# A change to a kernel

A Trainium2 kernel in raw Bass. Each change is traced through the code before it is run; then its result is given, and at the end why.

## The inputs

From the reference program:

~~~python
D_MODEL = 1024
BATCH = 1
SEQ = 512
DEPTH = 1
CHUNK = 64
Q_BLOCK = 128
FOX_HEADS = 8
FOX_HEAD_DIM = 64
FOX_WIDTH = FOX_HEADS * FOX_HEAD_DIM
GLA_HEADS = 4
GLA_KEY_DIM = 128
GLA_VAL_DIM = 256
GLA_QK_WIDTH = GLA_HEADS * GLA_KEY_DIM
GLA_V_WIDTH = GLA_HEADS * GLA_VAL_DIM
GLA_GATE_RANK = 16
GLA_GATE_TEMP = 16.0
GLA_NORM_EPS = 1e-5
PEER_HEADS = 8
PEER_N_KEYS = 128
PEER_N_EXPERTS = PEER_N_KEYS * PEER_N_KEYS
PEER_QUERY_DIM = 256
PEER_HALF = PEER_QUERY_DIM // 2
PEER_TOPK = 16
PEER_TOKEN_BLOCK = 128
ALPHA = (2.0 * DEPTH) ** 0.25
BETA = (8.0 * DEPTH) ** -0.25
LN_EPS = 1e-5
IN_SPLIT_SIZES = (FOX_WIDTH, FOX_WIDTH, FOX_WIDTH, FOX_HEADS,
                  GLA_QK_WIDTH, GLA_QK_WIDTH, GLA_V_WIDTH, GLA_V_WIDTH, GLA_GATE_RANK,
                  D_MODEL, D_MODEL)
IN_WIDTH = sum(IN_SPLIT_SIZES)
IN_SPLIT_POINTS = tuple(int(v) for v in np.cumsum(IN_SPLIT_SIZES)[:-1])
kernel_name = "hybrid_fox_gla_peer_block"
_drawn_inputs = setup_inputs
def setup_inputs(seed: int = 0) -> dict:
    key = jax.random.key(seed)
    ks = jax.random.split(key, 17)
    f32 = jnp.float32
    nrm = lambda k, shape: jax.random.normal(k, shape, f32)
    L = DEPTH
    return {
        "x": nrm(ks[0], (BATCH, SEQ, D_MODEL)),
        "w_in": nrm(ks[1], (L, D_MODEL, IN_WIDTH)) * D_MODEL ** -0.5,
        "fox_f_bias": 3.0 + 0.5 * nrm(ks[2], (L, FOX_HEADS)),
        "gla_gate_up": nrm(ks[3], (L, GLA_GATE_RANK, GLA_QK_WIDTH)) * GLA_GATE_RANK ** -0.5,
        "gla_gate_bias": 0.1 * nrm(ks[4], (L, GLA_QK_WIDTH)),
        "gla_norm_gain": 1.0 + 0.02 * nrm(ks[5], (L, GLA_HEADS, GLA_VAL_DIM)),
        "w_out_fox": nrm(ks[6], (L, FOX_WIDTH, D_MODEL)) * FOX_WIDTH ** -0.5,
        "w_out_gla": nrm(ks[7], (L, GLA_V_WIDTH, D_MODEL)) * GLA_V_WIDTH ** -0.5,
        "w_out": nrm(ks[8], (L, D_MODEL, D_MODEL)) * (D_MODEL ** -0.5 * BETA),
        "ln1_gain": 1.0 + 0.02 * nrm(ks[9], (L, D_MODEL)),
        "ln1_bias": 0.02 * nrm(ks[10], (L, D_MODEL)),
        "peer_w_query": nrm(ks[11], (L, D_MODEL, PEER_HEADS, PEER_QUERY_DIM)) * D_MODEL ** -0.5,
        "peer_sub_keys": nrm(ks[12], (L, PEER_HEADS, 2, PEER_N_KEYS, PEER_HALF)) * PEER_HALF ** -0.5,
        "peer_expert_u": nrm(ks[13], (L, PEER_N_EXPERTS, D_MODEL)) * D_MODEL ** -0.5,
        "peer_expert_v": nrm(ks[14], (L, PEER_N_EXPERTS, D_MODEL)) * BETA,
        "ln2_gain": 1.0 + 0.02 * nrm(ks[15], (L, D_MODEL)),
        "ln2_bias": 0.02 * nrm(ks[16], (L, D_MODEL)),
    }
def setup_inputs(seed=0):
    import zlib
    import numpy as np
    out = dict(_drawn_inputs(seed))
    spreads = {}
    factors = {'gla_norm_gain': 3.729, 'ln2_gain': 2.862, 'ln2_bias': 2.858}
    for name, (base, spread) in spreads.items():
        noise = np.random.default_rng([zlib.crc32(name.encode()), seed]).standard_normal(out[name].shape)
        drawn = base * np.exp(spread * noise) if base else spread * noise
        out[name] = __import__('jax').numpy.asarray(drawn.astype(out[name].dtype))
    for name, factor in factors.items():
        out[name] = (out[name] * factor).astype(out[name].dtype)
    return out
~~~

## The kernel

This version passes the check below. Parts that the changes do not touch are left out, as marked.

~~~python
from contextlib import ExitStack
import concourse.bass as bass
from concourse import mybir
ALU = mybir.AluOpType
ACT = mybir.ActivationFunctionType
AX = mybir.AxisListType
F32 = mybir.dt.float32
F32R = mybir.dt.float32r
BF16 = mybir.dt.bfloat16
U32 = mybir.dt.uint32
P = 128
D = 1024
S = 512
KC = D // P
TB = S // P
CHUNK = 64
NCH = S // CHUNK
FH, FD = 8, 64
GH, GK, GV = 4, 128, 256
GRANK = 16
SMALL = 32 + GRANK
GATE_TEMP = 16.0
PH = 8
NKEY = 128
TOPK = 16
HP = 2 * PH
ALPHA = 2.0 ** 0.25
EPS = 1e-5
NEG = -1e30
NEG_REPLACE = -3.0e38
QW = 1024
RING = 8
STAGE = 4
UNIT = 4
NUNIT = NKEY // UNIT
KIB = 1024
NPICK = PH * TOPK
ND = S - P
DENSE = TB - 1
HEAD_PICKS = TOPK
FILLS = 32
FIRST_FILL = 10
WT = 6
UNITS_HELD = 3
GATHER = 8
TILE_US = 5.44
Q_LATE = 4
Q_SOON = 3
POOL_TILES = 14
FIRST_BEST_US = 11.5
EXP_AT = {6: 0, 19: 1, 33: 2, 48: 3}
Q_SLOTS = 8
SC_SLOTS = 4
WIDE, NARROW = 4, 4
NCAND = WIDE * TOPK + (TOPK - WIDE) * NARROW
CHUNK_PICKS = 8
FIRST_PICK = 6
LAST_PICK = 122
LN_FIRST = 123
TAIL_TILES = 5
WARM = 3
FIRST_BESIDE, BESIDE, FIRST_SCATTER = 10, 2, 14
EARLY_CELLS, PAIR_CELLS, LATE_CELLS = 155, 216, 13
PAIR_FIRST, PAIRS = 56, 32
PAIR_END = PAIR_FIRST + 2 * PAIRS
COMBINE_AT = PAIR_FIRST - 4
HALF = S // 2
HK = KC // 2
def picks_by(v):
    return max(0, min(NPICK, (v - FIRST_PICK + 1) * NPICK // (LAST_PICK - FIRST_PICK + 1)))
def tile_due(cell):
    first = BESIDE * (POOL_TILES - FIRST_BESIDE)
    if cell < EARLY_CELLS:
        return FIRST_SCATTER + max(0, cell - first) * (PAIR_FIRST - FIRST_SCATTER) // (EARLY_CELLS - first)
    return PAIR_END + (cell - EARLY_CELLS - PAIR_CELLS) * 3 // LATE_CELLS
def product_due(cell):
    return (cell - EARLY_CELLS) * 7 * PAIRS // PAIR_CELLS + 1
def product_at(q, part):
    if part <= 1:
        return part if q == 0 else 7 * q - 1 + part
    order = 7 * q + (3, 2, 4, 5).index(part) + 2 if part < 6 else 7 * q + 8
    return order - 2 if part == 6 and q == PAIRS - 1 else order
def on_vector(tile):
    return tile >= POOL_TILES
def build(nc, xT, x, mix_stream, fox_stream, small_w, fox_f_bias, gate_up, gate_bias, gla_gain,
          ln1_gain, ln1_bias, ln2_gain, ln2_bias, keysT, expert_uT, expert_v, out):
    gate_dram = nc.dram_tensor("gate_scratch", [NKEY, P, ND], F32, kind="Internal").ap()
    act_dram = nc.dram_tensor("activation_scratch", [NKEY, P, S], F32, kind="Internal").ap()
    with ExitStack() as ctx:
        origin = (nc.sbuf_base + 127) // 128 * 128
        ctx.enter_context(nc.sbuf_tensor("arena", [P, (411 * KIB // 2 + 128) // 4], F32))
        def at(name, shape, dt, kib):
            return nc.alloc_sbuf_tensor_at(name, shape, dt, offset=origin + int(kib * KIB))
        stage = at("stage", [P, STAGE, QW], F32, 0)
        w_hi = at("w_hi", [P, RING, QW], F32R, 16)
        w_lo = at("w_lo", [P, RING, QW], F32R, 48)
        x_hi = at("x_hi", [P, KC, S], F32R, 80)
        x_lo = at("x_lo", [P, KC, S], F32R, 96)
        Q = 112
# ... lines 100 to 142 left out
        scat_gate = at("scat_gate", [P, DENSE, NPICK], F32, Q + 77.5)
# ... lines 144 to 155 left out
        E = Q + 80
# ... lines 157 to 202 left out
        bank = [ctx.enter_context(nc.psum_tensor(f"bank{i}", [P, 512], F32)) for i in range(8)]
# ... lines 204 to 206 left out
        def sem(name):
            return ctx.enter_context(nc.semaphore(name))
        landed = [sem(f"landed{i}") for i in range(STAGE)]
        hi_done, split_done, quarter_used = sem("hi_done"), sem("split_done"), sem("quarter_used")
        const_made, pool_step = sem("const_made"), sem("pool_step")
        xt_in = [sem(f"xt_in{i}") for i in range(5)]
        small_in, gate_up_in, bias_in, gla_gain_in, gain_in = sem("small_in"), sem("gate_up_in"), sem("bias_in"), sem("gla_gain_in"), sem("gain_in")
        xt_hi, xt_split = sem("xt_hi"), sem("xt_split")
        sel_made, sel_ready = sem("sel_made"), sem("sel_ready")
        small_done, glr_ready, ff_ready, cum_ready = sem("small_done"), sem("glr_ready"), sem("ff_ready"), sem("cum_ready")
        aux_done, proj_evac = sem("aux_done"), sem("proj_evac")
        la_ready, kdec_ready = sem("la_ready"), sem("kdec_ready")
        warm_made = sem("warm_made")
        ind_made, tot_turned, etot_ready = sem("ind_made"), sem("tot_turned"), sem("etot_ready")
        z_parts, later_ready, la_hi_done, la_split = sem("z_parts"), sem("later_ready"), sem("la_hi_done"), sem("la_split")
        fill_done, fill_evac = sem("fill_done"), sem("fill_evac")
        fox_logits, fox_max, fox_exp, fox_norm = sem("fox_logits"), sem("fox_max"), sem("fox_exp"), sem("fox_norm")
        fox_turned, fox_pT, fox_pv, fox_hi, fox_split = sem("fox_turned"), sem("fox_pT"), sem("fox_pv"), sem("fox_hi"), sem("fox_split")
        kv_done, state_done, o_read, o_evac = sem("kv_done"), sem("state_done"), sem("o_read"), sem("o_evac")
        rms_sqrt, silu_ready, o_gated = sem("rms_sqrt"), sem("silu_ready"), sem("o_gated")
        wout_done = sem("wout_done")
        oT_done, oT_hi, oT_split = sem("oT_done"), sem("oT_hi"), sem("oT_split")
        sig_ready, merged, m_hi_done, m_split = sem("sig_ready"), sem("merged"), sem("m_hi_done"), sem("m_split")
        x_in, ln_var, ln_sqrt, x1_ready, acc_ready = sem("x_in"), sem("ln_var"), sem("ln_sqrt"), sem("x1_ready"), sem("acc_ready")
        x1T_done, x1T_hi, x1T_split = sem("x1T_done"), sem("x1T_hi"), sem("x1T_split")
        q_evac, keys_in = sem("q_evac"), sem("keys_in")
        q_part, q_tokens, q_turned = sem("q_part"), sem("q_tokens"), sem("q_turned")
        sc_done, sc_evac, first_done = sem("sc_done"), sem("sc_evac"), sem("first_done")
        best_ready, gate_exp, eidx_ready = sem("best_ready"), sem("gate_exp"), sem("eidx_ready")
        zeros_made, zero_filled, scat_ready = sem("zeros_made"), sem("zero_filled"), sem("scat_ready")
        scattered = [sem(f"scattered{b}") for b in range(DENSE)]
        gathered = [sem(f"gathered{i}") for i in range(GATHER)]
        act_got = [sem(f"act_got{i}") for i in range(NPICK // CHUNK_PICKS)]
        picked, value_split = sem("picked"), sem("value_split")
        act_written = [sem("act_written_a"), sem("act_written_b")]
        gates_in = [sem(f"gates_in{i}") for i in range(UNITS_HELD)]
        act_in = [sem(f"act_in{i}") for i in range(UNITS_HELD)]
        gelu_done, wt_mul, wt_hi_done, wt_done = sem("gelu_done"), sem("wt_mul"), sem("wt_hi_done"), sem("wt_done")
        ffn_done = sem("ffn_done")
        ln2_in, ln2_var, ln2_sqrt, y_ready, y_out = sem("ln2_in"), sem("ln2_var"), sem("ln2_sqrt"), sem("y_ready"), sem("y_out")
        act_step, dve_step = sem("act_step"), sem("dve_step")
        mix_made, mix_rounded, mix_split = sem("mix_made"), sem("mix_rounded"), sem("mix_split")
        sum_made, part_hi, part_done = sem("sum_made"), sem("part_hi"), sem("part_done")
        prod_done, kept_done, joined = sem("prod_done"), sem("kept_done"), sem("joined")
        n_proj = 9 * 4
        first_merge = n_proj
        first_wout = first_merge + 4 * KC
        first_query = first_wout + 8
        first_expert = first_query + HP
        first_value = first_expert + NKEY
        HEADS = [(0, h) for h in range(4)]
        for b in range(DENSE):
            for h in range(4):
                HEADS += [(b, h + 4)] + [(b + 1, h)] * (b + 1 < DENSE)
        CELLS = [(b, h, k) for b, h in HEADS for k in range(h * HEAD_PICKS, (h + 1) * HEAD_PICKS)]
        X_PIECES = [0, 1, 2, 4, 6, 8]
        PT_UNITS = ["fq", "fk", "z", "fv", "sfx", "tot"]
        AUX = ["z", "sfx", "tot"]
        FILL = [("gk", r) for r in range(TB)] + [("gq", r) for r in range(TB)]
        FILL += [(name, r) for name in ("gv0", "gv1", "gg0", "gg1") for r in range(TB)]
        FILL_LAG = 2
        STREAMED = ["fq", "fk", "fv", "gk", "gq", "gv0", "gv1", "gg0", "gg1"]
        first_fill = 4 * STREAMED.index("gk")
        def fill_quarters_used(halves):
            used = 0
            for h in range(halves):
                name, r = FILL[h // 2]
                if name == "gq":
                    used += h % 2
                elif r == TB - 1:
                    used += 2
            return used
        def wait_fill(eng, p):
            name, r = FILL[p]
            if name == "gq":
                eng.wait_ge(quarter_used, first_fill + 4 + r + 1)
            elif r == TB - 1:
                eng.wait_ge(quarter_used, 4 * STREAMED.index(name) + 4)
            else:
                eng.wait_ge(fill_done, sum(q != "gq" and rr < TB - 1 for q, rr in FILL[:p + 1]))
        def fox_at(i):
            c, j = divmod(i, 2 * TB)
            return 2 * c + j % 2, j // 2
        q_bank = [bank[c] for c in range(Q_LATE)] + [bank[4 + c % 2] for c in range(Q_LATE, HP)]
        score_bank = [bank[5 if c == 0 else (6, 1, 2, 3)[c % 4]] for c in range(HP)]
        def score_event(c):
            return c + 1 if c < Q_LATE else c + 2
        def wait_product(eng, name, r):
            if name in AUX:
                eng.wait_ge(aux_done, 4 * AUX.index(name) + r + 1)
            else:
                by_column = name in ("fq", "fk", "gq")
                eng.wait_ge(quarter_used, 4 * STREAMED.index(name) + (r + 1 if by_column else 4))
        def wait_split(eng, n):
            tile = n - first_expert
            if PAIR_FIRST <= tile < PAIR_END:
                eng.wait_ge(part_done, 7 * ((tile - PAIR_FIRST) // 2 + 1))
            elif on_vector(tile):
                eng.wait_ge(value_split, sum(on_vector(k) and not PAIR_FIRST <= k < PAIR_END for k in range(tile + 1)))
            else:
                eng.wait_ge(split_done, n + 1 - sum(on_vector(k) for k in range(tile + 1)))
        def part_slot(q, part):
            group = ((first_expert + PAIR_FIRST) // 4 + q) % 2
            slot = 4 * group + part // 2
            return slot, slice(part % 2 * 512, part % 2 * 512 + 512)
# ... lines 312 to 314 left out
            def load(n, src, width=QW):
                if n >= STAGE:
                    wait_split(sp, n - STAGE)
                sp.dma_start(stage[:, n % STAGE, 0:width], src).then_inc(landed[n % STAGE], 16)
            def load_x(j):
                k = slice(X_PIECES[j], X_PIECES[j + 1])
                sp.dma_start(xT_raw[:, k, :], xT[:, k, :]).then_inc(xt_in[j], 16)
            def zero_fill(f):
                if f == 0:
                    sp.wait_ge(zeros_made, 1)
                u = NKEY * ND // P // FILLS
                cells = gate_dram.rearrange("i j t -> (i j t)").rearrange("(p n c) -> p n c", p=P, c=P)
                sp.dma_start(cells[:, u * f:u * f + u, :],
                             zeros[:].unsqueeze(1).broadcast_to([P, u, P])).then_inc(zero_filled, 16)
# ... lines 329 to 356 left out
        def _(pool):
            steps = [0]
            def step(ins):
                steps[0] += 1
                ins.then_inc(pool_step, 1)
                pool.wait_ge(pool_step, steps[0])
            step(nc.gpsimd.memset(ident[:], 0.0))
            step(nc.gpsimd.memset(ident_b[:], 0.0))
# ... lines 365 to 385 left out
            def split_low(n, slot, width):
                pool.wait_ge(hi_done, n + 1)
                nc.gpsimd.tensor_tensor(w_lo[:, slot, 0:width], stage[:, slot % STAGE, 0:width],
                                        w_hi[:, slot, 0:width], ALU.subtract).then_inc(split_done, 1)
            def make_head_sel():
                step(nc.gpsimd.memset(head_sel_raw[:], 0.0))
                for q in range(4):
                    ins = nc.gpsimd.affine_select(out=head_sel_raw[:], in_=head_sel_raw[:], compare_op=ALU.not_equal,
                                                  fill=-1.0, base=-32 * q, pattern=[[-1, FH], [0, P]], channel_multiplier=1)
                    if q < 3:
                        step(ins)
                ins.then_inc(sel_made, 1)
            for n in range(1, first_expert):
                if n == 1:
                    pool.wait_ge(split_done, 1)
                    pool.wait_ge(xt_split, KC)
                if n == 6:
                    make_head_sel()
                if n == first_query:
                    pool.wait_ge(x1_ready, TB - 1)
                fox = first_merge <= n < first_wout and (n - first_merge) % 4 == 3
                split_low(n, n % RING, 512 if fox else QW)
            acts = act_dram.rearrange("i j (t o) -> (i j t) o", o=1)
            rows = expert_v.rearrange("e p c -> (e p) c")
            def gather_act(k):
                nc.gpsimd.indirect_dma_start(out=weight[:, k:k + 1], out_offset=None, in_=acts,
                                             in_offset=bass.IndirectOffsetOnAxis(ap=aidx[:, k:k + 1], axis=0)
                                             ).then_inc(act_got[k // CHUNK_PICKS], 16)
            def gather_row(k):
                if k >= GATHER:
                    pool.wait_ge(picked, 2 * (k - GATHER + 1))
                nc.gpsimd.indirect_dma_start(out=gat[:, k % GATHER, :], out_offset=None, in_=rows,
                                             in_offset=bass.IndirectOffsetOnAxis(ap=eidx[:, k:k + 1], axis=0)
                                             ).then_inc(gathered[k % GATHER], 16)
            gate_cells = gate_dram.rearrange("i j (t o) -> (i j t) o", o=1)
            def scatter(cell):
                b, h, k = CELLS[cell]
                if k % HEAD_PICKS == 0:
                    pool.wait_ge(scat_ready, PH * b + h + 1)
                    if h >= 1:
                        pool.wait_ge(scattered[b], 16 * HEAD_PICKS * h)
                nc.gpsimd.indirect_dma_start(out=gate_cells,
                                             out_offset=bass.IndirectOffsetOnAxis(ap=scat_idx[:, b, k:k + 1], axis=0),
                                             in_=scat_gate[:, b, k:k + 1], in_offset=None).then_inc(scattered[b], 16)
            sent = 0
            for tile in range(POOL_TILES):
                split_low(first_expert + tile, (first_expert + tile) % RING, QW)
                if tile == FIRST_BESIDE:
                    pool.wait_ge(zero_filled, 16 * FILLS)
                if tile >= FIRST_BESIDE:
                    for _ in range(BESIDE):
                        scatter(sent)
                        sent += 1
            for cell in range(sent, NPICK * DENSE):
                if EARLY_CELLS <= cell < EARLY_CELLS + PAIR_CELLS:
                    pool.wait_ge(prod_done, product_due(cell))
                elif tile_due(cell) > tile_due(cell - 1):
                    pool.wait_ge(quarter_used, first_expert + tile_due(cell))
                scatter(cell)
            pool.wait_ge(eidx_ready, 1)
            pool.wait_ge(quarter_used, first_value)
            for k in range(4):
                gather_row(k)
            for parity in range(2):
                pool.wait_ge(act_written[parity], 16 * NKEY // 2)
            for k in range(CHUNK_PICKS):
                gather_act(k)
            acts_due = CHUNK_PICKS
            for k in range(4, NPICK):
                gather_row(k)
                while acts_due < min(NPICK, 2 * k, k + 2 * CHUNK_PICKS):
                    gather_act(acts_due)
                    acts_due += 1
        @block.tensor
        def _(pe):
            mm, tr = nc.tensor.matmul, nc.tensor.transpose
            def mm3(dst, l_hi, l_lo, r_hi, r_lo, first, last, used_before=0):
                ins = mm(dst, l_lo, r_hi, start=first, stop=False)
                if used_before:
                    ins.then_inc(quarter_used, used_before)
                mm(dst, l_hi, r_lo, start=False, stop=False)
                return mm(dst, l_hi, r_hi, start=False, stop=last)
            quarter = [0]
            def columns(dst, a_hi, a_lo, kc=KC):
                n = quarter[0]
                pe.wait_ge(split_done, n + 1)
                s = n % RING
                for k in range(kc):
                    c = slice(k * P, (k + 1) * P)
                    ins = mm3(dst, w_hi[:, s, c], w_lo[:, s, c], a_hi[:, k, :], a_lo[:, k, :], k == 0, k == kc - 1)
                quarter[0] += 1
                return ins.then_inc(quarter_used, 1)
            def rows(dsts, a_hi, a_lo):
                for q in range(4):
# ... lines 480 to 482 left out
                    for kk in range(2):
                        k = 2 * q + kk
                        c = slice(kk * 512, kk * 512 + 512)
                        for t in range(TB):
                            r = slice(t * P, (t + 1) * P)
                            ins = mm3(dsts[t][:], a_hi[:, k, r], a_lo[:, k, r], w_hi[:, s, c], w_lo[:, s, c],
                                      k == 0, k == KC - 1)
                    ins.then_inc(quarter_used, 1)
                    quarter[0] += 1
                return ins
# ... lines 493 to 500 left out
            for k in range(KC):
                pe.wait_ge(xt_split, k + 1)
                w = slice(k * P, (k + 1) * P)
                ins = mm3(bank[0][:], w_hi[:, 0, w], w_lo[:, 0, w], x_hi[:, k, :], x_lo[:, k, :], k == 0, k == KC - 1)
            ins.then_inc(quarter_used, 1)
            quarter[0] += 1
            for k in range(3, KC):
# ... lines 508 to 540 left out
            NS = FH * TB
            assert 8 * TB == NS
            pe.wait_ge(proj_evac, 4 * PT_UNITS.index("sfx") + 3)
            def fill(i, quarters=range(4)):
# ... lines 545 to 556 left out
                for k in [4 * half + q for q in quarters]:
                    if name == "gq":
# ... lines 559 to 564 left out
                        if k == KC - 1:
                            ins.then_inc(quarter_used, 1)
                    else:
                        n = 4 * STREAMED.index(name) + k // 2
# ... lines 569 to 573 left out
                        if r == TB - 1 and k % 2 == 1:
                            ins.then_inc(quarter_used, 1)
                        elif r < TB - 1 and k == KC - 1:
                            ins.then_inc(fill_done, 1)
            def logits(i):
                h, qb = fox_at(i)
                c, w = h // 2, (qb + 1) * P
                pair = [(fox_bank[a], slice(64 * a, 64 * a + 64), h + a) for a in range(2)]
                for L, r, head in pair:
                    mm(L[:, 0:w], fqT[r, c, qb * P:w], fkT[r, c, 0:w], start=True, stop=False)
                for L, r, head in pair:
                    mm(L[:, 0:w], head_sel[r, head, :], cum_parts[r, 0:w], start=False, stop=False)
                for L, r, head in pair:
                    mm(L[:, qb * P:w], ident_b[:], mask_b[:], start=False, stop=True).then_inc(fox_logits, 1)
            def turn_probs(s):
                h, qb = fox_at(s)
                pe.wait_ge(fox_norm, s + 1)
                if s >= 2:
                    pe.wait_ge(fox_pT, s - 1)
                for kb in range(qb + 1):
                    ins = tr(bank[3 + s % 2][:, kb * P:(kb + 1) * P], probs[:, s % 4, kb * P:(kb + 1) * P], ident[:])
                ins.then_inc(fox_turned, 1)
# ... lines 596 to 609 left out
            for i in range(0, NS + 4, 2):
# ... lines 611 to 624 left out
                if i == 2:
                    pe.wait_ge(proj_evac, 4 * len(PT_UNITS))
                    for h in range(GH):
                        ins = tr(bank[6][:, NCH * h:NCH * h + NCH], tot_rows[:, h * GK:(h + 1) * GK], ident[0:NCH, 0:NCH])
# ... lines 629 to 680 left out
            def turn_x1(t):
                pe.wait_ge(x1_ready, t + 1)
                for half in range(2):
                    for j in range(4):
                        k = 4 * half + j
                        ins = tr(bank[2 * t + half][:, j * P:(j + 1) * P], x1[:, t, k * P:(k + 1) * P], ident[:])
                    ins.then_inc(x1T_done, 1)
            def out_part(t, half, k):
                n = first_wout + 4 * half + k // 2
                r, c = slice(t * P, (t + 1) * P), slice(k % 2 * 512, k % 2 * 512 + 512)
                return mm3(bank[2 * t + half][:], m_hi[:, k, r], m_lo_parts[k // 4][:, k % 4, r],
                           w_hi[:, n % RING, c], w_lo[:, n % RING, c], k == 0, k == KC - 1)
# ... lines 693 to 701 left out
            for t in range(1, TB):
                for half in range(2):
                    for k in range(KC):
# ... lines 705 to 707 left out
                        if t == TB - 1 and k % 2 == 1:
                            ins.then_inc(quarter_used, 1)
                        elif k == KC - 1:
                            ins.then_inc(wout_done, 1)
            quarter[0] += 8
            def key_scores(c, blocks):
                ts = range(TB) if blocks is None else range(blocks)
                for t in ts:
                    ins = mm(score_bank[c][:, t * P:(t + 1) * P], qT[:, c % Q_SLOTS, t * P:(t + 1) * P], keys[:, c, :],
                             start=True, stop=True)
                ins.then_inc(sc_done, 1)
# ... lines 719 to 736 left out
            for k in range(KC):
                w = slice(k * P, (k + 1) * P)
                ins = mm3(bank[7][:, 0:Q_LATE * P], x_hi[:, k, late], x_lo[:, k, late], w_hi[:, slots, w], w_lo[:, slots, w],
                          k == 0, k == KC - 1)
            ins.then_inc(quarter_used, Q_LATE)
            quarter[0] += Q_LATE
            for c in range(Q_LATE, HP):
# ... lines 744 to 768 left out
            def score_tile(tile):
                n = first_expert + tile
                s = n % RING
                wait_split(pe, n)
                if tile >= 2:
                    pe.wait_ge(gelu_done, tile - 1)
                for c in range(KC):
                    w = slice(c * P, (c + 1) * P)
                    ins = mm3(bank[tile % 2][:], w_hi[:, s, w], w_lo[:, s, w], x_hi[:, c, :], x_lo[:, c, :],
                              c == 0, c == KC - 1, 2 if tile == PAIR_END and c == 0 else 0)
                ins.then_inc(quarter_used, 1)
            low, high = slice(0, HALF), slice(HALF, S)
            moving = [(x_hi[:, 0:HK, low], x_lo[:, 0:HK, low]), (mix_hi[0], mix_lo[0]), (x_hi[:, HK:KC, low], x_lo[:, HK:KC, low]),
# ... lines 782 to 784 left out
            def product(q, part, dst, opens):
# ... lines 786 to 788 left out
                for k in range(HK):
                    c = slice(half.start + k * P, half.start + (k + 1) * P)
                    for w, m in ((w_lo, b_hi), (w_hi, b_lo), (w_hi, b_hi)):
# ... lines 792 to 794 left out
                        if part == 3 and q >= 1 and k == 0 and w is w_lo:
                            ins.then_inc(quarter_used, 2)
                return ins.then_inc(prod_done, 1)
            def first_products(q):
                if q >= 2:
                    pe.wait_ge(gelu_done, PAIR_FIRST + 2 * (q - 1))
                product(q, 0, chain_bank[q % 2], True)
                if q >= 2:
                    pe.wait_ge(joined, 3 * (q - 2) + 2)
                product(q, 1, last_bank[q % 2], True)
# ... lines 805 to 827 left out
            def value_part(v, b, half):
                n = first_value + v
                s, w = n % RING, v % WT
                r, c = slice((b - 1) * P, b * P), slice(half * 512, half * 512 + 512)
                return mm3(bank[2 * b + half][:], wt_hi[:, w, r], wt_lo[:, w, r], w_hi[:, s, c], w_lo[:, s, c],
                           v == 0, v == NKEY - 1)
            for v in range(NKEY - TAIL_TILES):
                wait_split(pe, first_value + v)
                pe.wait_ge(wt_done, v + 1)
                for b in range(1, TB):
                    for half in range(2):
                        ins = value_part(v, b, half)
                ins.then_inc(quarter_used, 1)
            for v in range(NKEY - TAIL_TILES, NKEY):
                wait_split(pe, first_value + v)
# ... lines 843 to 849 left out
        def _(sc):
            act_f = nc.scalar.activation
            steps = [0]
            def step(ins):
                steps[0] += 1
                ins.then_inc(act_step, 1)
                sc.wait_ge(act_step, steps[0])
            next_hi = [0]
            def round_quarter(n, slot, width, land, free):
                sc.wait_ge(landed[slot % STAGE], land)
                if free is not None:
                    sc.wait_ge(quarter_used, free)
                act_f(w_hi[:, slot, 0:width], stage[:, slot % STAGE, 0:width], ACT.Copy).then_inc(hi_done, 1)
            def ahead(n):
# ... lines 864 to 938 left out
            NS = FH * TB
            def evac_fill(p):
                name, r = FILL[p]
                wait_fill(sc, p)
                if name == "gq":
                    act_f(gqT[:, r, :], fill_bank[p][:], ACT.Copy, scale=GK ** -0.5).then_inc(fill_evac, 1)
                elif name == "gg0":
                    act_f(silu_a[:, r, :], fill_bank[p][:], ACT.Silu).then_inc(fill_evac, 1)
                else:
                    c = 512 * (name == "gv1")
                    if p == 2 * TB:
                        sc.wait_ge(xt_split, KC)
                    act_f(gv[:, r, c:c + 512], fill_bank[p][:], ACT.Copy).then_inc(fill_evac, 1)
# ... lines 952 to 1004 left out
            def round_merged(d):
                sc.wait_ge(merged, d + 1)
                act_f(m_hi[:, d, :], sig_b[:, d % 2, :], ACT.Copy).then_inc(m_hi_done, 1)
            for d in range(KC):
# ... lines 1009 to 1011 left out
                ahead(first_merge + 4 * d + 5)
                sc.wait_ge(quarter_used, first_merge + 4 * d + 1)
                act_f(sig_a[:, d % 2, :], b[0][:], ACT.Sigmoid).then_inc(sig_ready, 1)
                if d >= 1:
                    round_merged(d - 1)
                ahead(first_merge + 4 * d + 7)
                if d >= 2:
                    sc.wait_ge(m_split, d - 1)
                sc.wait_ge(quarter_used, first_merge + 4 * d + 2)
                act_f(sig_b[:, d % 2, :], b[1][:], ACT.Sigmoid).then_inc(sig_ready, 1)
            ahead(first_wout + 5)
            sc.wait_ge(quarter_used, first_wout)
            sc.dma_start(ln_g1[:], ln1_gain.broadcast_to([P, D])).then_inc(gain_in, 16)
            sc.dma_start(ln_b1[:], ln1_bias.broadcast_to([P, D])).then_inc(gain_in, 16)
# ... lines 1026 to 1029 left out
            def round_x1(t):
                for half in range(2):
                    sc.wait_ge(x1T_done, 2 * t + half + 1)
                    act_f(x_hi[:, 4 * half:4 * half + 4, t * P:(t + 1) * P],
                          bank[2 * t + half][:].rearrange("p (k t) -> p k t", k=4), ACT.Copy).then_inc(x1T_hi, 1)
# ... lines 1035 to 1064 left out
            ahead(first_query + 7)
            sc.wait_ge(quarter_used, first_query + Q_LATE)
            act_f(tmp[:, 0, 0:Q_LATE * P], bank[7][:, 0:Q_LATE * P], ACT.Copy).then_inc(q_tokens, 1)
            for c in range(Q_LATE, HP):
# ... lines 1069 to 1075 left out
                if c >= Q_LATE + 2:
                    evac_scores(score_event(c - 2))
                sc.wait_ge(quarter_used, first_query + c + 1)
                if c >= Q_SLOTS:
                    sc.wait_ge(sc_done, score_event(c - Q_SLOTS) if c >= Q_SLOTS + Q_LATE else Q_LATE + 1)
                act_f(qT[:, c % Q_SLOTS, :], q_bank[c][:], ACT.Copy).then_inc(q_evac, 1)
                if c == Q_LATE + 1:
                    evac_scores(Q_LATE + 1)
            ahead(first_expert + 3)
            evac_scores(score_event(HP - 2))
            evac_scores(score_event(HP - 1))
            def exp_gates(t):
                sc.wait_ge(best_ready, t + 1)
                act_f(ijg[:, t % 2, 2, :], ijg[:, t % 2, 2, :], ACT.Exp).then_inc(gate_exp, 1)
            def gelu_tile(t):
                sc.wait_ge(quarter_used, first_expert + t + 1)
                if t >= 2:
                    sc.wait_ge(act_written[t % 2], 16 * (t // 2))
                act_f(act_out[t % 2][:], bank[t % 2][:], ACT.Gelu).then_inc(gelu_done, 1)
            def store_tile(t):
                sc.wait_ge(gelu_done, t + 1)
                sc.dma_start(act_dram[t], act_out[t % 2][:]).then_inc(act_written[t % 2], 16)
            def load_acts(u):
                for parity in range(2):
                    sc.wait_ge(act_written[parity], 16 * (2 * u + 2))
                sc.dma_start(act[u % UNITS_HELD][:], act_dram[UNIT * u:UNIT * u + UNIT, :, 0:ND].rearrange("c p t -> p c t")
                             ).then_inc(act_in[u % UNITS_HELD], 16)
            def load_gates(u):
                if u == 0:
                    for b in range(DENSE):
                        sc.wait_ge(scattered[b], 16 * NPICK)
                sc.dma_start(gates[u % UNITS_HELD][:], gate_dram[UNIT * u:UNIT * u + UNIT].rearrange("c p t -> p c t")
                             ).then_inc(gates_in[u % UNITS_HELD], 16)
            def round_weight(v):
                sc.wait_ge(wt_mul, v + 1)
                if v >= WT:
                    sc.wait_ge(quarter_used, first_value + v - WT + 1)
                act_f(wt_hi[:, v % WT, :], act[v // UNIT % UNITS_HELD][:, v % UNIT, :], ACT.Copy).then_inc(wt_hi_done, 1)
            def round_part(q, part):
                n = first_expert + PAIR_FIRST + 2 * q + (part == 6)
                slot, half = part_slot(q, part)
                if q >= 2:
                    sc.wait_ge(prod_done, product_at(q - 2, part) + 1)
                else:
                    sc.wait_ge(quarter_used, first_expert + PAIR_FIRST - 4 + 4 * q)
                if part in (0, 2, 6):
                    sc.wait_ge(landed[n % STAGE], 16 * (n // STAGE + 1))
                    src = stage[:, n % STAGE, 0:512] if part == 0 else stage[:, n % STAGE, 512:1024]
                else:
                    made = (1, 3, 4, 5).index(part)
                    sc.wait_ge(sum_made, 4 * q + made + 1)
                    src = w_sum[:, q % 2, made, :]
                act_f(w_hi[:, slot, half], src, ACT.Copy).then_inc(part_hi, 1)
            def keep(q, which):
                part, b = ((0, bank[2 + q % 2]), (1, bank[6 + q % 2]), (3, bank[2 + q % 2]), (5, bank[2 + q % 2]))[which]
                sc.wait_ge(prod_done, product_at(q, part) + 1)
                if q >= 1:
                    sc.wait_ge(joined, 3 * (q - 1) + (1, 3, 2, 3)[which])
                act_f(kept[:, which, :], b[:, 0:HALF], ACT.Copy).then_inc(kept_done, 1)
            def gelu_first(q):
                sc.wait_ge(joined, 3 * q + 2)
                act_f(act_out[0][:], act_out[0][:], ACT.Gelu).then_inc(gelu_done, 1)
            def gelu_second(q):
                t = PAIR_FIRST + 2 * q + 1
                sc.wait_ge(prod_done, product_at(q, 6) + 1)
                sc.wait_ge(act_written[1], 16 * (t // 2))
                act_f(act_out[1][:, 0:HALF], bank[2 + q % 2][:, 0:HALF], ACT.Gelu)
                sc.wait_ge(joined, 3 * q + 3)
                act_f(act_out[1][:, HALF:S], act_out[1][:, HALF:S], ACT.Gelu).then_inc(gelu_done, 1)
# ... lines 1145 to 1167 left out
            for t in range(NKEY):
# ... lines 1169 to 1188 left out
                if t == NKEY - 8:
                    sc.wait_ge(quarter_used, first_expert + PAIR_END)
                    load_acts(0)
                    load_acts(1)
# ... lines 1193 to 1197 left out
            for half in range(2):
                act_f(bank[half][:], x1[:, DENSE, half * 512:half * 512 + 512], ACT.Copy, scale=ALPHA).then_inc(acc_ready, 1)
            def normalize(t):
                sc.wait_ge(ln2_var, t + 1)
                act_f(sd[:, t:t + 1], mv[:, t, 1:2], ACT.Sqrt, bias=eps_col).then_inc(ln2_sqrt, 1)
            for v in range(1, NKEY):
# ... lines 1204 to 1210 left out
                if v == LN_FIRST:
                    sc.wait_ge(picked, 2 * NPICK)
                    sc.dma_start(ln_g2[:], ln2_gain.broadcast_to([P, D])).then_inc(ln2_in, 16)
                    sc.dma_start(ln_b2[:], ln2_bias.broadcast_to([P, D])).then_inc(ln2_in, 16)
# ... lines 1215 to 1219 left out
        def _(dve):
            v = nc.vector
            steps = [0]
            def step(ins):
                steps[0] += 1
                ins.then_inc(dve_step, 1)
                dve.wait_ge(dve_step, steps[0])
# ... lines 1227 to 1265 left out
            NS = FH * TB
# ... lines 1267 to 1287 left out
            def scale_block(t):
                if t == 0:
                    dve.wait_ge(gla_gain_in, 16)
                dve.wait_ge(rms_sqrt, t + 1)
                step(v.reciprocal(rs[:, 4 * t:4 * t + 4], rs[:, 4 * t:4 * t + 4]))
                for h in range(GH):
                    c = slice(h * GV, (h + 1) * GV)
                    ins = v.scalar_tensor_tensor(out=o[:, t, c], in0=o[:, t, c], scalar=rs[:, 4 * t + h:4 * t + h + 1],
                                                 in1=gla_gain_sb[:, c], op0=ALU.mult, op1=ALU.mult)
                return ins
# ... lines 1298 to 1330 left out
            def split_merged(d):
                dve.wait_ge(m_hi_done, d + 1)
                v.tensor_tensor(m_lo_parts[d // 4][:, d % 4, :], sig_b[:, d % 2, :], m_hi[:, d, :],
                                ALU.subtract).then_inc(m_split, 1)
            for d in range(KC):
                b = bank[4 * (d % 2):4 * (d % 2) + 4]
                dve.wait_ge(sig_ready, 2 * d + 2)
                dve.wait_ge(quarter_used, first_merge + 4 * d + 4)
                v.tensor_tensor(sig_a[:, d % 2, :], sig_a[:, d % 2, :], b[3][:], ALU.mult)
                step(v.tensor_tensor(sig_b[:, d % 2, :], sig_b[:, d % 2, :], b[2][:], ALU.mult))
# ... lines 1341 to 1344 left out
            def norm_stats(src, t):
                for half in range(2):
                    ins = v.bn_stats(stats[:, 12 * t + 6 * half:12 * t + 6 * half + 6], src[:, half * 512:half * 512 + 512])
                step(ins)
                return v.bn_aggr(mv[:, t, :], stats[:, 12 * t:12 * t + 12])
            def norm_apply(src, t, gain, bias, var, sqrt, done, parts=1):
                dve.wait_ge(var, t + 1)
                v.scalar_tensor_tensor(out=src, in0=src, scalar=mv[:, t, 0:1], in1=gain[:],
                                       op0=ALU.subtract, op1=ALU.mult)
                dve.wait_ge(sqrt, t + 1)
                step(v.reciprocal(sd[:, t:t + 1], sd[:, t:t + 1]))
                for part in range(parts):
                    c = slice(part * D // parts, (part + 1) * D // parts)
                    v.scalar_tensor_tensor(out=src[:, c], in0=src[:, c], scalar=sd[:, t:t + 1], in1=bias[:, c],
                                           op0=ALU.mult, op1=ALU.add).then_inc(done, 1)
            def split_x1(t):
                for half in range(2):
                    dve.wait_ge(x1T_hi, 2 * t + half + 1)
                    k = slice(4 * half, 4 * half + 4)
                    v.tensor_tensor(x_lo[:, k, t * P:(t + 1) * P], bank[2 * t + half][:].rearrange("p (k t) -> p k t", k=4),
                                    x_hi[:, k, t * P:(t + 1) * P], ALU.subtract).then_inc(x1T_split, 1)
            dve.wait_ge(x_in, 16)
            dve.wait_ge(gain_in, 32)
            for t in range(TB):
                for half in range(2):
                    if t < TB - 1:
                        dve.wait_ge(wout_done, 2 * t + half + 1)
                    else:
                        dve.wait_ge(quarter_used, first_wout + 4 * half + 4)
                    c = slice(half * 512, half * 512 + 512)
                    ins = v.scalar_tensor_tensor(out=x1[:, t, c], in0=x1[:, t, c], scalar=ALPHA, in1=bank[2 * t + half][:],
# ... lines 1376 to 1384 left out
            def add_pick(k):
                dve.wait_ge(gathered[k % GATHER], 16 * (k // GATHER + 1))
                for half in range(2):
                    c = slice(half * 512, half * 512 + 512)
                    if k >= 1:
                        dve.wait_ge(picked, 2 * k - 1 + half)
                    v.scalar_tensor_tensor(out=acc0[:, c] if k == NPICK - 1 else bank[half][:], in0=gat[:, k % GATHER, c],
                                           scalar=weight[:, k:k + 1], in1=bank[half][:],
                                           op0=ALU.mult, op1=ALU.add).then_inc(picked, 1)
            def weigh_picks(c):
                r = slice(c * CHUNK_PICKS, (c + 1) * CHUNK_PICKS)
                dve.wait_ge(act_got[c], 16 * CHUNK_PICKS)
                step(v.tensor_tensor(weight[:, r], weight[:, r], g0[:, r], ALU.mult))
            clock, next_split = [FIRST_BEST_US], [POOL_TILES]
            def split_value(tile):
                n = first_expert + tile
                dve.wait_ge(hi_done, n + 1 - (2 * PAIRS if tile >= PAIR_END else 0))
                v.tensor_tensor(w_lo[:, n % RING, :], stage[:, n % STAGE, :], w_hi[:, n % RING, :],
                                ALU.subtract).then_inc(value_split, 1)
            def passed(us):
                clock[0] += us
                while next_split[0] <= min(clock[0] / TILE_US + 3, PAIR_FIRST - 1):
                    split_value(next_split[0])
                    next_split[0] += 1
                    clock[0] += 1.25
# ... lines 1410 to 1453 left out
            def pair_sums(t):
                v.tensor_copy(top_if[:], top_i[:, t, :, :])
                tv = top_v[:, t, :, :].rearrange("p (h s) k -> p h s k", s=2)
                wide, narrow = [P, PH, WIDE, TOPK], [P, PH, TOPK - WIDE, NARROW]
                split = WIDE * TOPK
                v.tensor_tensor(pairs[:, :, 0:split].rearrange("p h (a b) -> p h a b", a=WIDE),
                                tv[:, :, 0, 0:WIDE].unsqueeze(3).broadcast_to(wide),
                                tv[:, :, 1, :].unsqueeze(2).broadcast_to(wide), ALU.add)
                step(v.tensor_tensor(pairs[:, :, split:NCAND].rearrange("p h (a b) -> p h a b", a=TOPK - WIDE),
                                     tv[:, :, 0, WIDE:TOPK].unsqueeze(3).broadcast_to(narrow),
                                     tv[:, :, 1, 0:NARROW].unsqueeze(2).broadcast_to(narrow), ALU.add))
                passed(2.2)
            def second_level(t):
                top16(best, pos, pairs, PH)
                v.tensor_tensor(ijg[:, t % 2, 2, :].rearrange("p (h k) -> p h k", h=PH), best[:],
                                best[:, :, 0:1].broadcast_to(heads), ALU.subtract).then_inc(best_ready, 1)
# ... lines 1470 to 1494 left out
            def finish_gates(t):
                dve.wait_ge(gate_exp, t + 1)
                gx = ijg[:, t % 2, 2, :].rearrange("p (h k) -> p h k", h=PH)
                step(v.tensor_reduce(gsum, gx, AX.X, ALU.add))
                step(v.reciprocal(grec, gsum))
                share = grec.unsqueeze(2).broadcast_to(heads)
                dst = g0 if t == DENSE else raw_gate[:]
                step(v.tensor_tensor(dst.rearrange("p (h k) -> p h k", h=PH), gx, share, ALU.mult))
            def add_earlier_heads(t):
                work = cand[:].rearrange("p h n -> p (h n)")
                for h in range(1, PH):
                    n, own = h * TOPK, slice(h * TOPK, (h + 1) * TOPK)
                    grid = [P, TOPK, n]
                    same = work[:, 0:TOPK * n].rearrange("p (k l) -> p k l", k=TOPK)
                    step(v.tensor_tensor(same, spare[:, own].unsqueeze(2).broadcast_to(grid),
                                         spare[:, 0:n].unsqueeze(1).broadcast_to(grid), ALU.is_equal))
                    step(v.tensor_tensor(same, same, raw_gate[:, 0:n].unsqueeze(1).broadcast_to(grid), ALU.mult))
                    step(v.tensor_reduce(weight[:, own], same, AX.X, ALU.add))
                    v.tensor_tensor(scat_gate[:, t, own], raw_gate[:, own], weight[:, own], ALU.add).then_inc(scat_ready, 1)
                    passed(0.4 + 0.85 * h)
            def cells(dst, t, width):
                step(v.tensor_scalar(cell_no[:], spare[:], float(width), float(t * P), ALU.mult, ALU.add))
                step(v.tensor_scalar(cell_no[:], cell_no[:], token[:], None, ALU.add))
                return v.tensor_copy(dst, cell_no[:])
            def expert_numbers(t):
                step(v.scalar_tensor_tensor(out=spare[:], in0=ijg[:, t % 2, 0, :], scalar=float(NKEY), in1=ijg[:, t % 2, 1, :],
                                            op0=ALU.mult, op1=ALU.add))
# ... lines 1522 to 1524 left out
            for t in range(TB):
# ... lines 1526 to 1530 left out
                if t < DENSE:
                    step(cells(scat_idx[:, t, :], t, ND))
                    v.tensor_copy(scat_gate[:, t, 0:TOPK], raw_gate[:, 0:TOPK]).then_inc(scat_ready, 1)
                    add_earlier_heads(t)
                else:
# ... lines 1536 to 1552 left out
            def weight_sums(q):
                n = first_expert + PAIR_FIRST + 2 * q
                a, b = stage[:, n % STAGE, :], stage[:, (n + 1) % STAGE, :]
                sums = w_sum[:, q % 2, :, :]
                dve.wait_ge(landed[n % STAGE], 16 * (n // STAGE + 1))
                dve.wait_ge(landed[(n + 1) % STAGE], 16 * ((n + 1) // STAGE + 1))
                v.tensor_tensor(sums[:, 0, :], b[:, 0:512], b[:, 512:1024], ALU.add).then_inc(sum_made, 1)
                dve.wait_ge(sum_made, 4 * q + 1)
                v.tensor_tensor(sums[:, 1, :], sums[:, 0, :], a[:, 0:512], ALU.subtract).then_inc(sum_made, 1)
                dve.wait_ge(sum_made, 4 * q + 2)
                v.tensor_tensor(sums[:, 2, :], a[:, 512:1024], sums[:, 1, :], ALU.subtract).then_inc(sum_made, 1)
                v.tensor_tensor(sums[:, 3, :], a[:, 0:512], b[:, 0:512], ALU.subtract).then_inc(sum_made, 1)
            def part_low(q, part):
                n = first_expert + PAIR_FIRST + 2 * q + (part == 6)
                slot, half = part_slot(q, part)
                if part in (0, 2, 6):
                    src = stage[:, n % STAGE, 0:512] if part == 0 else stage[:, n % STAGE, 512:1024]
                else:
                    src = w_sum[:, q % 2, (1, 3, 4, 5).index(part), :]
                dve.wait_ge(part_hi, 7 * q + part + 1)
                v.tensor_tensor(w_lo[:, slot, half], src, w_hi[:, slot, half], ALU.subtract).then_inc(part_done, 1)
            def join(q, which):
                t = PAIR_FIRST + 2 * q
                if which == 0:
                    dve.wait_ge(prod_done, product_at(q, 2) + 1)
                    dve.wait_ge(kept_done, 4 * q + 1)
                    dve.wait_ge(act_written[0], 16 * (t // 2))
                    v.tensor_tensor(act_out[0][:, 0:HALF], bank[4 + q % 2][:, 0:HALF], kept[:, 0, :], ALU.add).then_inc(joined, 1)
                elif which == 1:
                    dve.wait_ge(prod_done, product_at(q, 4) + 1)
                    dve.wait_ge(kept_done, 4 * q + 3)
                    v.tensor_tensor(act_out[0][:, HALF:S], bank[6 + q % 2][:, 0:HALF], kept[:, 2, :], ALU.add).then_inc(joined, 1)
# ... lines 1585 to 1617 left out
            def weigh(w):
                u, k = divmod(w, UNIT)
                if k == 0:
                    dve.wait_ge(gates_in[u % UNITS_HELD], 16 * (u // UNITS_HELD + 1))
                    dve.wait_ge(act_in[u % UNITS_HELD], 16 * (u // UNITS_HELD + 1))
                a = act[u % UNITS_HELD][:, k, :]
                v.tensor_tensor(a, a, gates[u % UNITS_HELD][:, k, :], ALU.mult).then_inc(wt_mul, 1)
            def weight_low(w):
                dve.wait_ge(wt_hi_done, w + 1)
                v.tensor_tensor(wt_lo[:, w % WT, :], act[w // UNIT % UNITS_HELD][:, w % UNIT, :], wt_hi[:, w % WT, :],
                                ALU.subtract).then_inc(wt_done, 1)
# ... lines 1629 to 1632 left out
            for w in range(NKEY):
# ... lines 1634 to 1644 left out
                if w == LN_FIRST:
                    dve.wait_ge(picked, 2 * NPICK)
                    norm_stats(acc0[:], 0).then_inc(ln2_var, 1)
                if w == LN_FIRST + 2:
# ... lines 1649 to 1660 left out
def kernel(**inputs):
# ... lines 1662 to 1664 left out
    def of(name):
        return np.ascontiguousarray(inputs[name])[0]
# ... lines 1667 to 1671 left out
    def columns(w, c):
        k = w.shape[0] // P
        return w[:, c * P:(c + 1) * P].reshape(k, P, P).transpose(1, 0, 2).reshape(P, k * P)
    def rows(w, half, q):
        return w[2 * P * q:2 * P * (q + 1), 512 * half:512 * half + 512].reshape(2, P, 512).transpose(1, 0, 2).reshape(P, 1024)
# ... lines 1677 to 1704 left out
    args = {k: nc.dram_tensor(f"in_{k}", a.shape, mybir.dt.from_np(a.dtype), kind="ExternalInput").ap()
            for k, a in arrays.items()}
    out = nc.dram_tensor("out_0", (S, D), F32, kind="ExternalOutput").ap()
# ... lines 1708 to 1711 left out
~~~

## The check

Each version is built for the chip and then run in the instruction-level simulator with its race detector on. The run must end, and the outputs must be finite and agree with the reference within bounds. A version can fail by a data race, a semaphore race, a deadlock, NaN or inf, wrong values, a read of memory that it has not written, or a refusal by the build. The simulator fills memory that was never written with NaN and refuses most reads of bytes that still belong to an earlier tile.

## Change 1, to the kernel above

~~~diff
--- before.py
+++ after.py
@@ -60,7 +60,8 @@
 TAIL_TILES = 5
 WARM = 3
 FIRST_BESIDE, BESIDE, FIRST_SCATTER = 10, 2, 14
-EARLY_CELLS, PAIR_CELLS, LATE_CELLS = 155, 216, 13
+IN_FLIGHT = 3
+EARLY_CELLS, PAIR_CELLS, LATE_CELLS = 155, 208, 21
 PAIR_FIRST, PAIRS = 56, 32
 PAIR_END = PAIR_FIRST + 2 * PAIRS
 COMBINE_AT = PAIR_FIRST - 4
@@ -72,7 +73,7 @@
     first = BESIDE * (POOL_TILES - FIRST_BESIDE)
     if cell < EARLY_CELLS:
         return FIRST_SCATTER + max(0, cell - first) * (PAIR_FIRST - FIRST_SCATTER) // (EARLY_CELLS - first)
-    return PAIR_END + (cell - EARLY_CELLS - PAIR_CELLS) * 3 // LATE_CELLS
+    return PAIR_END + (cell - EARLY_CELLS - PAIR_CELLS) * 5 // LATE_CELLS
 def product_due(cell):
     return (cell - EARLY_CELLS) * 7 * PAIRS // PAIR_CELLS + 1
 def product_at(q, part):
@@ -418,8 +419,12 @@
                                              in_offset=bass.IndirectOffsetOnAxis(ap=eidx[:, k:k + 1], axis=0)
                                              ).then_inc(gathered[k % GATHER], 16)
             gate_cells = gate_dram.rearrange("i j (t o) -> (i j t) o", o=1)
+            in_block = [sum(x[0] == c[0] for x in CELLS[:i + 1]) for i, c in enumerate(CELLS)]
             def scatter(cell):
                 b, h, k = CELLS[cell]
+                if cell >= IN_FLIGHT:
+                    earlier = cell - IN_FLIGHT
+                    pool.wait_ge(scattered[CELLS[earlier][0]], 16 * in_block[earlier])
                 if k % HEAD_PICKS == 0:
                     pool.wait_ge(scat_ready, PH * b + h + 1)
                     if h >= 1:
@@ -437,10 +442,6 @@
                         scatter(sent)
                         sent += 1
             for cell in range(sent, NPICK * DENSE):
-                if EARLY_CELLS <= cell < EARLY_CELLS + PAIR_CELLS:
-                    pool.wait_ge(prod_done, product_due(cell))
-                elif tile_due(cell) > tile_due(cell - 1):
-                    pool.wait_ge(quarter_used, first_expert + tile_due(cell))
                 scatter(cell)
             pool.wait_ge(eidx_ready, 1)
             pool.wait_ge(quarter_used, first_value)
~~~

### Trace

1. The hunks in order.
 - Constants: `IN_FLIGHT = 3` is added. `PAIR_CELLS` goes from 216 to 208 and `LATE_CELLS` from 13 to 21.
 - `tile_due`: the late slope factor goes from 3 to 5.
 - `scatter`: a new list `in_block` is added, and a wait on `scattered[CELLS[cell - 3][0]]` at `16 * in_block[cell - 3]` before each scatter from cell 3 on.
 - The loop over remaining cells loses its waits on `prod_done` and `quarter_used`, leaving only `scatter(cell)`.
 - No buffer, bank, shape or operand is altered.

2. Constants. 155 + 208 + 21 = 384, and `NPICK * DENSE` = 128 * 3 = 384, so the partition of cells still adds up. In the printed lines `tile_due` and `product_due` were called only in the removed loop body, so their new slopes drive nothing on the Pool queue. Some lines are left out, and nothing is concluded about uses there.

3. Is `in_block` right and in range? `HEADS` begins (0,0), (0,1), (0,2), (0,3), then (0,4), (1,0), (0,5), (1,1), and so on, with sixteen picks each.
 - For cell 0, `in_block[0]` = 1. For cell 63 it is 64, all in block 0.
 - Cells 64..79 are (0,4), with counts 65..80. Cell 80 is (1,0), with count 1.
 - Cell 383 is in block 2, with count 128.
 - Each count equals the number of block-b scatters issued up to and including that cell, and the target is 16 times that. The last new wait is before cell 383, for cell 380: block 2, count 125, value 2000. The list is Python evaluated at build time, and each comparison inside `sum` sees a different `x`. It closes.

4. Can the new wait hang? Before cell n it waits for cell n-3, which the same queue issued earlier. Each scatter carries `.then_inc(scattered[b], 16)`, so the sum of issued increments always reaches the target. The wait at a head start, `pool.wait_ge(scattered[b], 16 * HEAD_PICKS * h)`, likewise asks only for issued cells of that block. `scat_ready` comes from VectorE in `add_earlier_heads` and in the printed head-0 copy. Its target `PH * b + h + 1` is at most 24, matching eight increments for each of three blocks. The new wait comes before it and relies only on issued DMAs. No cycle is visible.

5. The removed waits: what went with them? `prod_done` and `quarter_used` held Pool back until TensorE had advanced.
 - A scatter reads `scat_gate` and `scat_idx`, whose writes come before `scat_ready`, still awaited at each head start.
 - It writes `gate_dram`. The zero DMAs there are awaited in full by `pool.wait_ge(zero_filled, 16 * FILLS)` before the first scatter, at tile 10.
 - The reader `load_gates(0)` waits `scattered[b]` at `16 * NPICK` for all three blocks.
 - After the loop, `eidx_ready` and `quarter_used` at `first_value` still stand before the gathers, so the buffers `gat` takes over keep their order. `quarter_used` at `first_value` is later than any removed `tile_due` target below 128, and it covers them.
 Pacing went, not data order.

6. Can two scatters touch one cell of `gate_dram`? Within one head the picks of a token are distinct pairs, and different tokens use different columns. Across heads a token can repeat an expert, and then the later head's scatter carries the sum. The wait at h >= 1 asks for every scatter of the block issued so far: at (0,4) it asks for 16 * 64 = 1024, and exactly 64 block-0 scatters have been issued. At (1,1) it asks for 256, with sixteen issued. The old waits are therefore full counts, and no unawaited increment of that semaphore is in flight when they are tested. Data order does not rest on the new wait.

7. Can the new wait be met by increments other than those it names? First trip, cell 3: `earlier` = 0, so the wait is `scattered[0]` >= 16 * 1 = 16. Cells 0, 1 and 2 have all been issued, all with `b` = 0, and each will add 16 to the same `scattered[0]`. Cells 0 and 1 are issued beside tile 10 and cell 2 beside tile 11, with no wait on `scattered` between them. Between cell 0 and the test at cell 3, only `hi_done` through `split_low` is awaited, and that says nothing of scatter completion.

8. Is the completion of these DMAs ordered by the Pool queue? The Trainium skill's page on DMA says the sixteen engines of one DMA finish independently, each posting +1, and that two DMAs in flight sharing one semaphore can let a wait for the earlier one pass on early increments of the later one. It asks for one semaphore per in-flight slot. It also says that nothing orders DMAs across the sixteen engines. So 16 may consist, for example, of ten increments from cell 0 and six from cell 1. The wait at cell 3 does not identify cell 0's completion.

9. Middle trip, cell 75, in head (0,4): `earlier` = 72, count 73, target 1168. Cells 73 and 74 are also issued on `scattered[0]`, so up to 1200 can have arrived from a mix. Cell 81 in (1,0) waits for cell 78 on `scattered[0]`, count 79, target 1264, while cell 79 may still be in flight there. Last trip, cell 383: target 2000 on `scattered[2]`, with cells 381 and 382 in flight adding up to 32 more. The situation arises on nearly every trip.

10. Do other shared-semaphore waits in the code have this form?
 - `gathered` has one semaphore for each of `GATHER` slots, `landed` one for each stage slot, and `gates_in` and `act_in` one for each held unit.
 - `act_got` holds eight DMAs but is awaited only at `16 * CHUNK_PICKS`, the whole. `zero_filled` is awaited whole.
 - `act_written` has a store on a parity only after the previous one on it was awaited by `gelu_tile`.
 The new wait is the only printed partial count with later DMAs of the same semaphore outstanding.

11. Does that ambiguity corrupt data? From step 6, no. It can let more than three scatters be outstanding, but their cells are disjoint within a head, and the head-start waits are full. Wrong values or a data race are therefore not the expected symptom. The fault is in the semaphore itself.

12. Weighing. Constants, counts, ordering of `gate_dram`, freedom from deadlock and removal of the pacing all close. What stays open is `pool.wait_ge(scattered[CELLS[earlier][0]], 16 * in_block[earlier])`, met by increments of any of three scatters that nothing orders, first at cell 3 with target 16. It is present on every schedule. The remaining doubt is whether the detector treats completions on one Pool queue as ordered. The forecast is a semaphore race on `scattered[0]` at the first of the new waits.

Verdict before the run: it fails with a semaphore race (chance of passing: 24 in 100).

### Result

The version failed with a semaphore race.

~~~text
SemaphoreRace: Pool (I-1178) waits for semaphore $187 scattered0 >= 16, which can be met by Pool (I-1167) (incremented it to 16) and also by Pool (I-1175) (incremented it to 48): on hardware the wait may pass after either.
~~~

## Trying a fix

Steps 7 and 8 found it: I-1178 is the wait before cell 3, scattered0 >= 16, and I-1167 and I-1175 are two of the three unordered scatters, cells 0 to 2. A repair must await every issued increment; draining in threes keeps the block semaphores' other waits valid.

~~~diff
--- before.py
+++ after.py
@@ -420,10 +420,11 @@
                                              ).then_inc(gathered[k % GATHER], 16)
             gate_cells = gate_dram.rearrange("i j (t o) -> (i j t) o", o=1)
-            in_block = [sum(x[0] == c[0] for x in CELLS[:i + 1]) for i, c in enumerate(CELLS)]
             def scatter(cell):
                 b, h, k = CELLS[cell]
-                if cell >= IN_FLIGHT:
-                    earlier = cell - IN_FLIGHT
-                    pool.wait_ge(scattered[CELLS[earlier][0]], 16 * in_block[earlier])
+                if cell % IN_FLIGHT == 0:
+                    for block_no in range(DENSE):
+                        issued = sum(c[0] == block_no for c in CELLS[:cell])
+                        if issued:
+                            pool.wait_ge(scattered[block_no], 16 * issued)
                 if k % HEAD_PICKS == 0:
                     pool.wait_ge(scat_ready, PH * b + h + 1)
~~~

Before every third cell, each block's wait asks for all increments issued so far: 48 on `scattered[0]` at cell 3. Later scatters are ordered after that wait, so none can meet it early, and at most three remain outstanding. The targets never exceed issued work, so no new deadlock appears. The remaining risk is an ordering that the removed `prod_done` and `quarter_used` waits gave to left-out lines; the printed waits make that unlikely. Chance of passing: 88 in 100.

The patched version passed the check.

The run confirms that the partial count was the fault; it was not run on a chip. Every issued increment is now awaited before each third cell after cell 0, so the cure adds more order than needed: cell 3 also waits for cells 1 and 2, and the overlap between groups of three is given up. Nor is it true that a repair must await every issued increment: three semaphores used in rotation, one per in-flight slot, would let cell n wait for cell n-3 alone, with the block waits counted on them instead. It shows no race left by the removed pacing, though no run tested that removal alone.

## Why change 1 failed

For DMAs in flight, a wait may ask for less than everything issued on their semaphore only if the uncounted increments are ordered after the wait or after those it counts. The Trainium skill's DMA page gives DMAs in flight no such order. Before the change, the printed code tested `scattered` only at head starts and in `load_gates`, each time at the full count issued for that block.

On a chip the wait could really pass early, so the limit of three would not hold. By the printed code the order of writes rests on the full head-start waits, so values should survive. Whether the looser limit overfills the Pool descriptor ring is not settled; not run.

The trace in hindsight. Steps 7 and 8 decided it, and the message settles the doubt in step 12 about Pool queue order: the detector does not treat these completions as ordered.

Step 10 is false in "awaited by `gelu_tile`" as the guard for every store on a parity: the pair tiles' waits on `act_written` are in `join` and `gelu_second`. The conclusion about that semaphore is unchanged. Step 10's last sentence also overlooks `load_acts`: at `t == NKEY - 8` it waits on `act_written` at 32 for unit 0, a count that trails the stores issued by then. That wait is harmless: the stores beyond its count were issued only after earlier ones on their parity had been awaited in full.

Step 6's "distinct pairs" within a head rests on the left-out `top16`. Step 11's claim that values survive has no run behind it in the failing form; the patched version passed with full counts in place.

To carry over. When a change adds a wait to limit DMAs in flight, check whether its target equals everything issued so far on that semaphore. If the count trails the issued total, the wait is harmless if the increments it leaves out are ordered after the wait or after the ones it counts, as the stores behind `load_acts` are. Where nothing gives that order, await the full count or use one semaphore per in-flight slot.
